# A change to a kernel

A Trainium2 kernel in raw Bass. Each change is traced through the code before it is run; then its result is given, and at the end why.

## The inputs

From the reference program:

~~~python
D_MODEL = 1024
BATCH = 1
SEQ = 1024
DEPTH = 1
EPS = 1e-6
D_CONV = D_MODEL // 2
CONV_K = 3
HEAD_DIM = 64
N_HEADS = (D_MODEL // 2) // HEAD_DIM
N_KV_HEADS = 2
GQA_GROUP = N_HEADS // N_KV_HEADS
D_ATTN = N_HEADS * HEAD_DIM
D_KV = N_KV_HEADS * HEAD_DIM
WINDOW = 128
BLK = 128
D_MIX = D_CONV + D_ATTN
D_IN_PROJ = 3 * D_CONV + D_ATTN + 2 * D_KV
N_EXPERTS = 64
TOP_K = 8
N_GROUPS = 8
TOPK_GROUPS = 4
D_EXPERT = D_MODEL // 4
ROUTED_SCALE = 2.5
MOE_BLK = 128
kernel_name = "hymba_conv_swa_sink_alibi_moe_block"
_drawn_inputs = setup_inputs
def setup_inputs(seed: int = 0) -> dict:
    key = jax.random.key(seed)
    ks = jax.random.split(key, 20)
    f32 = jnp.float32
    nrm = lambda k, shape, scale: jax.random.normal(k, shape, f32) * scale
    gain = lambda k, shape: 1.0 + 0.02 * jax.random.normal(k, shape, f32)
    L = DEPTH
    return {
        "x": jax.random.normal(ks[0], (BATCH, SEQ, D_MODEL), f32),
        "mix_norm_w": gain(ks[1], (L, D_MODEL)),
        "w_in": nrm(ks[2], (L, D_MODEL, D_IN_PROJ), D_MODEL ** -0.5),
        "conv_w": nrm(ks[3], (L, CONV_K, D_CONV), CONV_K ** -0.5),
        "q_norm_w": gain(ks[4], (L, HEAD_DIM)),
        "k_norm_w": gain(ks[5], (L, HEAD_DIM)),
        "sinks": nrm(ks[6], (L, N_HEADS), 0.5),
        "conv_out_norm_w": gain(ks[7], (L, D_CONV)),
        "attn_out_norm_w": gain(ks[8], (L, D_ATTN)),
        "w_out": nrm(ks[9], (L, D_MIX, D_MODEL), D_MIX ** -0.5),
        "ffn_norm_w": gain(ks[10], (L, D_MODEL)),
        "w_router": nrm(ks[11], (L, D_MODEL, N_EXPERTS), D_MODEL ** -0.5),
        "router_bias": nrm(ks[12], (L, N_EXPERTS), 0.01),
        "w_exp_gate": nrm(ks[13], (L, N_EXPERTS, D_MODEL, D_EXPERT), D_MODEL ** -0.5),
        "w_exp_up": nrm(ks[14], (L, N_EXPERTS, D_MODEL, D_EXPERT), D_MODEL ** -0.5),
        "w_exp_down": nrm(ks[15], (L, N_EXPERTS, D_EXPERT, D_MODEL), D_EXPERT ** -0.5),
        "w_sh_gate": nrm(ks[16], (L, D_MODEL, D_EXPERT), D_MODEL ** -0.5),
        "w_sh_up": nrm(ks[17], (L, D_MODEL, D_EXPERT), D_MODEL ** -0.5),
        "w_sh_down": nrm(ks[18], (L, D_EXPERT, D_MODEL), D_EXPERT ** -0.5),
    }
def setup_inputs(seed=0):
    import zlib
    import numpy as np
    out = dict(_drawn_inputs(seed))
    spreads = {}
    factors = {}
    for name, (base, spread) in spreads.items():
        noise = np.random.default_rng([zlib.crc32(name.encode()), seed]).standard_normal(out[name].shape)
        drawn = base * np.exp(spread * noise) if base else spread * noise
        out[name] = __import__('jax').numpy.asarray(drawn.astype(out[name].dtype))
    for name, factor in factors.items():
        out[name] = (out[name] * factor).astype(out[name].dtype)
    return out
~~~

## The kernel

This version passes the check below. Parts that the changes do not touch are left out, as marked.

~~~python
from contextlib import ExitStack
import concourse.bass as bass
from concourse import mybir
F32 = mybir.dt.float32
BF16 = mybir.dt.bfloat16
I32 = mybir.dt.int32
ALU = mybir.AluOpType
ACT = mybir.ActivationFunctionType
AX = mybir.AxisListType
P = 128
EPS = 1e-6
BIG = 1e30
SCALE_ROUTED = 2.5
class Tile:
    def __init__(self, t):
        self.t, self.par, self.buf, self.use = t, t % 2, (t + 1) % 3, t // 3 + 1
        self.rows = slice(t * P, (t + 1) * P)
def hymba_moe(nc, x, mix_norm_w, w_in, conv_w, q_norm_w, k_norm_w, sinks, conv_out_norm_w, attn_out_norm_w,
              w_out, ffn_norm_w, w_router, router_bias, w_exp_gate, w_exp_up, w_exp_down, w_sh_gate, w_sh_up,
              w_sh_down, out):
    S, D = x.shape[1], x.shape[2]
    DC = conv_w.shape[2]
    HD = q_norm_w.shape[1]
    NH = sinks.shape[1]
    DA = NH * HD
    DIN = w_in.shape[2]
    DKV = (DIN - 3 * DC - DA) // 2
    NKV = DKV // HD
    HP = NH // NKV
    NE = w_router.shape[2]
    FE = w_exp_gate.shape[3]
    NG, TOPG, TOPK = 8, 4, 8
    EG = NE // NG
    NT = S // P
    KT = D // P
    FT = FE // P
    assert NT == 8 and KT == 8 and NKV == 2 and DC == DA == 512 and FT == 2
    HB = P // 2
    JMAX = S * TOPK // P + NE // 2
    JT = JMAX + 6
    MIN_JOBS = S * TOPK // P
    ROW = S + HB
    NSLOT = 4
    NSH = NT - 3
    NLATE = NT - NSH
    MERGES = (NSH + 1) // 2
    LATE_SLOT = (NE + 1) % NSLOT
    LATE_LOADS = (NE - NSLOT) // NSLOT + 2
    SLOTW = 3 * KT * FE
    x2, out2 = x[0], out[0]
    mixw_d, convw_d = mix_norm_w[0], conv_w[0]
    with ExitStack() as ctx:
        def sb(name, shape, dt=F32):
            return ctx.enter_context(nc.sbuf_tensor(name, shape, dt))
        def sem(name):
            return ctx.enter_context(nc.semaphore(name))
        u_dram = nc.dram_tensor("u_dram", [S + 2, DC], F32).ap()
        xn_dram = nc.dram_tensor("xn_dram", [S, D], F32).ap()
        xnT_dram = nc.dram_tensor("xnT_dram", [S, D], F32).ap()
        x1_dram = nc.dram_tensor("x1_dram", [S, D], F32).ap()
        table = nc.dram_tensor("slot_table", [NE * ROW, 2], F32).ap()
        psP = ctx.enter_context(nc.psum_tensor("psP", [P, 2, 512], F32))
        psT = ctx.enter_context(nc.psum_tensor("psT", [P, 8, 128], F32))
        psW = ctx.enter_context(nc.psum_tensor("psW", [P, 4, 512], F32))
        WIN = KT * DIN
        wts = sb("wts", [P, WIN + KT * D])
        w_in_sb = wts[:, 0:WIN].rearrange("p (k n) -> p k n", k=KT)
        w_out_sb = wts[:, WIN:WIN + KT * D].rearrange("p (k n) -> p k n", k=KT)
        assert WIN == 3 * SLOTW and KT * D >= SLOTW
        ident = sb("ident", [P, P])
# ... lines 71 to 88 left out
        AREA = 14 * 1024
        area = sb("area", [P, AREA])
        at = [0]
        def cut(words):
            at[0] += words
            assert at[0] <= AREA
            return area[:, at[0] - words:at[0]]
        x_sb = cut(3 * D).rearrange("p (b n) -> p b n", b=3)
        s_sb = cut(NH * 2 * P).rearrange("p (h k) -> p h k", h=NH)
# ... lines 98 to 149 left out
        GUW = KT * FE
# ... lines 151 to 153 left out
        gu1, gu0 = (cut(2 * GUW).rearrange("p (m n) -> p m n", m=2) for _ in range(2))
        hT = [cut(FE).rearrange("p (f n) -> p f n", f=FT) for _ in range(2)]
        base = cut(2 * NE)
        tab_i = cut(JT).bitcast(I32)
        tab_w = cut(JT)
        tabB_i = cut(JT)[0:HB, :].bitcast(I32)
        gu_b = [gu0.rearrange("p m (k f) -> p m k f", k=KT), gu1.rearrange("p m (k f) -> p m k f", k=KT)]
        dn_b = wts[:, NSLOT * SLOTW:NSLOT * SLOTW + FT * D]
        sg, hh = dsq[:, 0:FE], dsq[:, FE:2 * FE]
        xT = [bias[:, b * (NH // 2):(b + 1) * (NH // 2), :].rearrange("p h (a n) -> p (h a) n", n=P) for b in range(2)]
        xT_shared = [uT] + [area[:, o:o + D].rearrange("p (k n) -> p k n", k=KT) for o in (gates_at, gates_at + 2 * DC)] + \
            [xT[0], xT[1]] + [w.rearrange("p (k n) -> p k n", k=KT) for w in
                              (area[:, 2 * D:3 * D], convw[:, :, :].rearrange("p a n -> p (a n)")[:, 0:D], ffnw[:, :])]
        ab = area[:, 5 * D:5 * D + 2 * NLATE * D].rearrange("p (t c n) -> p t c n", t=NLATE, c=2)
        cnt_i = sb("cnt_i", [NE, 2], I32)
        nb_row = sb("nb_row", [NE, P], BF16)
# ... lines 170 to 244 left out
        s_th = sem("th")
        s_hT_ready = sem("hT_ready")
        s_down = sem("down")
        s_y_ready = sem("y_ready")
        s_xT_ready = sem("xT_ready")
        s_idx_cp = sem("idx_cp")
        s_added = [sem("added_out"), sem("added_x1")]
        s_merged = sem("merged")
        s_zero_st = sem("zero_st")
        s_ab = sem("ab_added")
        s_late = sem("late_ready")
        s_late_st = sem("late_st")
        ab_ld = [sem(f"ab_ld{t}") for t in range(NLATE)]
        s_jobs_ld = sem("jobs_ld")
        s_gu_copy = sem("gu_copy")
        s_dn_copy = sem("dn_copy")
        s_x_sq = sem("x_sq")
        x_ld = [sem(f"x_ld{b}") for b in range(3)]
        g_ld = [sem(f"g_ld{b}") for b in range(2)]
        r_ld = [sem(f"xT_ld{b}") for b in range(NT)]
        sh_st = [sem(f"sh_st{b}") for b in range(2)]
        win_ld = [sem(f"win_ld_{g}") for g in ("c", "h", "b", "q", "kv")]
        gu_ld = [sem(f"gu_ld{b}") for b in range(NSLOT)]
        dn_ld = [sem(f"dn_ld{b}") for b in range(NSLOT)]
        carried = {e.engine: sem(f"carried_{n}") for n, e in
                   (("sp", nc.sync), ("pool", nc.gpsimd), ("dve", nc.vector))}
        N_CONST = 11
        GROUPS = [("c", DC, DC), ("h", 2 * DC, DC), ("b", 0, DC), ("q", 3 * DC, DA), ("kv", 3 * DC + DA, 2 * DKV)]
        NGR = len(GROUPS)
        N_RT = NG + 17
        N_SL = 5
        CD = 15
        tiles = [Tile(t) for t in range(NT)]
        def front(step):
            for T in tiles[:-1]:
                N = tiles[T.t + 1]
                NN = tiles[T.t + 2] if T.t + 2 < NT else None
                step(T, N, NN, tiles[T.t - 1] if T.t else None)
        TB, TL = tiles[-2:]
        def side(j):
            return (NSH - j) % 2
        def k_bank(T):
            return 1 - side(0) if T.t == NT - 1 else (NGR * T.t + NGR - 1) % 2
        def shared_place(j):
            return xT_shared[j], r_ld[j]
        def pair_counts(eng, c):
            return (eng.value_load(n_jobs[0:1, 2 + c:3 + c], min_val=MIN_JOBS // 2 - c, max_val=JMAX // 2),
                    eng.value_load(n_jobs[0:1, 4 + c:5 + c], min_val=MIN_JOBS // 4 - c, max_val=JMAX // 4))
        def routed_jobs(eng, c, jobs, counts=None):
            pairs, full = counts or pair_counts(eng, c)
            with eng.Fori(0, full) as i:
                jobs(i * 2, (0, 1))
                jobs(i * 2 + 1, (0, 1))
            two = eng.alloc_register(f"two_{c}")
            eng.reg_load(two, n_jobs[0:1, 6 + c:7 + c])
            with eng.If_ne(two, 0):
                jobs(full * 2, (0, 1))
            one = eng.alloc_register(f"one_{c}")
            eng.reg_load(one, n_jobs[0:1, 8 + c:9 + c])
            with eng.If_ne(one, 0):
                jobs(pairs, (0,))
            return one
        def carry(eng):
            eng.sem_inc(carried[eng.engine], 1)
        def bc(ap, shape):
            return ap.to_broadcast(shape)
        block = ctx.enter_context(nc.Block())
        @block.sync
        def _(sp):
            def load_x(T):
                sp.dma_start(x_sb[:, T.buf], x2[T.rows, :]).then_inc(x_ld[T.buf], 16)
            load_x(tiles[0])
            for g, (_, c0, n) in enumerate(GROUPS):
                sp.dma_start(w_in_sb[:, :, c0:c0 + n], w_in[0].rearrange("(k p) n -> p k n", p=P)[:, :, c0:c0 + n]) \
                  .then_inc(win_ld[g], 16)
                if g == 2:
                    sp.wait_ge(s_const_pool, 15)
            load_x(tiles[1])
            sp.dma_start(w_out_sb, w_out[0].rearrange("(k p) n -> p k n", p=P)).then_inc(s_wout_ld, 16)
            load_x(tiles[2])
            sp.wait_ge(s_const_dve, 6)
            width = NE * ROW // (4 * P)
            sp.dma_start(table.rearrange("(p q j) c -> p q (j c)", p=P, q=4),
                         bc(tabT[:, 0:width, :].rearrange("p j c -> p (j c)").unsqueeze(1), [P, 4, 2 * width])) \
              .then_inc(s_init_st, 16)
            sp.dma_start(u_dram[0:2, :], zrow[:, :]).then_inc(s_init_st, 16)
            sp.wait_ge(s_init_st, 32)
            def shift_u(T):
                sp.wait_ge(s_u_ready, T.t + 1)
                sp.dma_start(u_dram[T.t * P + 2:(T.t + 1) * P + 2, :], u_sb).then_inc(s_u_st, 16)
                sp.wait_ge(s_u_st, (T.t + 1) * 16)
                if T.t:
                    sp.wait_ge(s_conv, T.t * 6)
                sp.dma_start(u1, u_dram[T.t * P + 1:(T.t + 1) * P + 1, :]).then_inc(s_u_ld, 16)
                sp.dma_start(u2, u_dram[T.t * P:(T.t + 1) * P, :]).then_inc(s_u_ld, 16)
            def store_xnT(T):
                sp.wait_ge(s_xnT_ready, T.t + 1)
                sp.dma_start(xnT_dram[T.rows, :], xnT.rearrange("p k n -> p (k n)")).then_inc(s_xnT_st, 16)
# ... lines 343 to 358 left out
            def load_gu(slot, gate, up):
                w = wts[:, slot * SLOTW:slot * SLOTW + 2 * GUW]
                sp.dma_start(w[:, 0:GUW], gate.rearrange("(p k) f -> p (k f)", k=KT)).then_inc(gu_ld[slot], 16)
                sp.dma_start(w[:, GUW:2 * GUW], up.rearrange("(p k) f -> p (k f)", k=KT)).then_inc(gu_ld[slot], 16)
            def load_dn(slot, down):
                w = wts[:, slot * SLOTW + 2 * GUW:(slot + 1) * SLOTW]
                sp.dma_start(w, down.rearrange("(p k) f -> p (k f)", k=FT)).then_inc(dn_ld[slot], 16)
            def load_w(slot, gate, up, down):
                load_gu(slot, gate, up)
                load_dn(slot, down)
            def shared_xT(j):
                buf, ld = shared_place(j)
                sp.dma_start(buf.rearrange("p k n -> p (k n)"), xnT_dram[j * P:(j + 1) * P, :]).then_inc(ld, 16)
            def shared_out(j):
                sp.wait_ge(s_y_ready, j + 1)
                sp.dma_start(out2[j * P:(j + 1) * P, :], ysb[:, side(j)]).then_inc(sh_st[side(j)], 16)
            sp.wait_ge(s_xnT_st, 16 * (NT - 2))
# ... lines 376 to 388 left out
            sp.wait_ge(s_xnT_st, 16 * (NT - 1))
            shared_xT(6)
            sp.wait_ge(s_x1_ready, NT)
            load_w(3, w_exp_gate[0, 2], w_exp_up[0, 2], w_exp_down[0, 2])
            sp.wait_ge(x1_st[TL.par], (TL.t // 2 + 1) * 16)
            sp.wait_ge(s_xn_ready, 3 * NT)
            shared_xT(5)
            store_xnT(TL)
            shared_out(0)
            shared_out(1)
            shared_out(2)
            sp.wait_ge(s_sc_tab, 16 * NT * 8)
            sp.wait_ge(s_xnT_st, 16 * NT)
            sp.wait_ge(s_xn_ready, 3 * NT)
            shared_xT(7)
            for j in range(3, NSH - 1):
                shared_out(j)
            def expert(w, e):
                return w[0, bass.ds(e, 1)].rearrange("a k f -> (a k) f")
            sp.wait_ge(s_down, NSH)
            load_w(0, w_exp_gate[0, 3], w_exp_up[0, 3], w_exp_down[0, 3])
            shared_out(NSH - 1)
            sp.wait_ge(s_n_jobs, 4)
            with sp.Fori(0, (NE - NSLOT) // NSLOT) as i:
                for k in range(NSLOT):
                    e = i * NSLOT + NSLOT + k
                    slot = (k + 1) % NSLOT
                    ended_at = sp.value_load(jend_i[0:1, bass.ds(e - NSLOT, 1)], min_val=0, max_val=JMAX)
                    sp.wait_ge(s_gu, ended_at + NSH)
                    load_gu(slot, expert(w_exp_gate, e), expert(w_exp_up, e))
                    sp.wait_ge(s_down, ended_at + NSH)
                    load_dn(slot, expert(w_exp_down, e))
            ended_at = sp.value_load(jend_i[0:1, NE - NSLOT:NE - NSLOT + 1], min_val=0, max_val=JMAX)
            sp.wait_ge(s_gu, ended_at + NSH)
            load_gu(LATE_SLOT, w_sh_gate[0], w_sh_up[0])
            sp.wait_ge(s_down, ended_at + NSH)
            load_dn(LATE_SLOT, w_sh_down[0])
            n = sp.value_load(n_jobs[0:1, 0:1], min_val=MIN_JOBS, max_val=JMAX)
            for b in range(2):
                sp.wait_ge(s_added[b], n * 16)
            carry(sp)
            sp.wait_ge(s_gu_copy, n + 2)
            for t in range(NLATE):
                r = slice((NSH + t) * P, (NSH + t + 1) * P)
                sp.dma_start(ab[:, t, 0], out2[r, :]).then_inc(ab_ld[t], 16)
                sp.dma_start(ab[:, t, 1], x1_dram[r, :]).then_inc(ab_ld[t], 16)
            for t in range(NLATE):
                sp.wait_ge(s_late, t + 1)
                sp.dma_start(out2[(NSH + t) * P:(NSH + t + 1) * P, :], ab[:, t, 1]).then_inc(s_late_st, 16)
            sp.wait_ge(s_merged, 16 * MERGES)
            sp.wait_ge(s_late_st, 16 * NLATE)
            carry(sp)
        @block.gpsimd
        def _(pool):
            def const(dst, src):
                pool.dma_start(dst, src, allow_slow_non_contiguous=True).then_inc(s_const_ld, 16)
            pool.dma_start(mixw[:, :], mix_norm_w[0].rearrange("(k p) -> p k", p=P),
                           allow_slow_non_contiguous=True).then_inc(s_mixw_ld, 16)
            nc.gpsimd.memset(minus_half[:, :], -0.5).then_inc(s_const_pool, 1)
            nc.gpsimd.memset(ident[:, :], 0.0).then_inc(s_const_pool, 1)
            pool.wait_ge(s_const_pool, 2)
            nc.gpsimd.affine_select(out=ident[:, :], in_=ident[:, :], compare_op=ALU.not_equal, fill=1.0, base=0,
                                    pattern=[[-1, P]], channel_multiplier=1).then_inc(s_const_pool, 1)
            def rsqrt(out_, in_, n, sem_, before):
                pool.wait_ge(sem_, before)
                nc.gpsimd.tensor_tensor(out_, in_, minus_half[:, 0:n], ALU.pow).then_inc(sem_, 1)
            def rsqrt_x(T):
                rsqrt(st_x[:, 2:3], st_x[:, 1:2], 1, s_x_rms, T.t * 2 + 1)
            rsqrt_x(tiles[0])
            const(outw[:, 0:KT // 2], conv_out_norm_w[0].rearrange("(k p) -> p k", p=P))
            const(outw[:, KT // 2:KT], attn_out_norm_w[0].rearrange("(k p) -> p k", p=P))
            for h in range(NKV):
                const(qw[h * HD:(h + 1) * HD, :], q_norm_w[0].rearrange("(p a) -> p a", a=1))
                const(kw[h * HD:(h + 1) * HD, :], k_norm_w[0].rearrange("(p a) -> p a", a=1))
            const(sink[:, :], sinks[0].partition_broadcast(P))
            const(convw[:, :, :].rearrange("p k n -> p (k n)"), conv_w[0].rearrange("k n -> (k n)").partition_broadcast(P))
            const(ffnw[:, :], ffn_norm_w[0].partition_broadcast(P))
            const(rbias[:, :], router_bias[0].partition_broadcast(P))
            const(wr[:, :, :].rearrange("p k n -> p (k n)"), w_router[0].rearrange("(p k) n -> p (k n)", k=KT))
            nc.gpsimd.memset(ones_bf[:, :], 1.0).then_inc(s_const_pool, 1)
            nc.gpsimd.memset(tri_bf[:, :], 1.0).then_inc(s_const_pool, 1)
            nc.gpsimd.memset(upper_bf[:, :], 1.0).then_inc(s_const_pool, 1)
            nc.gpsimd.memset(gtri[:, :, :], 1.0).then_inc(s_const_pool, 1)
            pool.wait_ge(s_const_pool, 7)
            nc.gpsimd.affine_select(out=tri_bf[:, :], in_=tri_bf[:, :], compare_op=ALU.is_gt, fill=0.0, base=0,
                                    pattern=[[1, P]], channel_multiplier=-1).then_inc(s_const_pool, 1)
            nc.gpsimd.affine_select(out=upper_bf[:, 0:NE], in_=upper_bf[:, 0:NE], compare_op=ALU.is_gt, fill=0.0,
# ... lines 476 to 487 left out
            def store(T):
                pool.wait_ge(s_xn_ready, (T.t + 1) * 3)
                pool.dma_start(xn_dram[T.rows, :], xn).then_inc(s_xn_st, 16)
                pool.dma_start(x1_dram[T.rows, :], x_sb[:, T.buf]).then_inc(x1_st[T.par], 16)
            def rsqrt_qk(T):
                rsqrt(st_q[:, 2, :], st_q[:, 1, :], NH + NKV, s_qk_norm, T.t * 8 + 5)
            def rsqrt_yc(T):
                rsqrt(st_y[:, 2, 0:1], st_y[:, 1, 0:1], 1, s_yc_rms, T.t * 2 + 1)
            def rsqrt_ya(T):
                rsqrt(st_y[:, 2, 1:2], st_y[:, 1, 1:2], 1, s_ya_rms, T.t * 2 + 1)
            def rsqrt_xn(T):
                rsqrt(st_n[:, 2:3], st_n[:, 1:2], 1, s_xn_ready, T.t * 3 + 1)
            def scatter_slots(t):
                if t == 0:
                    pool.wait_ge(s_init_st, 32)
                pool.wait_ge(s_slots, N_SL * (t + 1))
                for j in range(8):
                    n = t * 8 + j
                    pool.indirect_dma_start(out=table[:, :],
                                            out_offset=bass.IndirectOffsetOnAxis(ap=slot_i[:, n:n + 1], axis=0),
                                            in_=pay[:, t, j, :], in_offset=None).then_inc(s_sc_tab, 16)
# ... lines 509 to 540 left out
            def gather(j, par, copies):
                pool.wait_ge(s_xg_t, j - (NSH + 1))
                nc.gpsimd.tensor_copy(gidx[:, par:par + 1], tab_i[:, bass.ds(j - NSH, 1)]).then_inc(s_idx_cp, 1)
                pool.wait_ge(s_idx_cp, copies + 1)
                carry(pool)
                pool.indirect_dma_start(out=xg[:, par], out_offset=None, in_=xn_dram[:, :],
                                        in_offset=bass.IndirectOffsetOnAxis(ap=gidx[:, par:par + 1], axis=0),
                                        bounds_check=S - 1, oob_is_err=False).then_inc(g_ld[par], 16)
            def first_gather(r):
                if r >= 2:
                    pool.wait_ge(s_xg_t, r - 1)
                pool.indirect_dma_start(out=xg[:, r % 2], out_offset=None, in_=xn_dram[:, :],
                                        in_offset=bass.IndirectOffsetOnAxis(ap=tab_i[:, r:r + 1], axis=0),
                                        bounds_check=S - 1, oob_is_err=False).then_inc(g_ld[r % 2], 16)
            def scatter(j, par, copies):
                nc.gpsimd.tensor_copy(sidx[0][:, par:par + 1], tab_i[0:HB, bass.ds(j - NSH, 1)]).then_inc(s_idx_cp, 1)
                nc.gpsimd.tensor_copy(sidx[1][:, par:par + 1], tabB_i[:, bass.ds(j - NSH, 1)]).then_inc(s_idx_cp, 1)
                pool.wait_ge(s_idx_cp, copies + 2)
                pool.wait_ge(s_y_ready, j + 1)
                for b in range(2):
                    pool.wait_ge(sh_st[b], 16 * ((NSH + b) // 2))
                for b in range(2):
                    r = slice(b * HB, (b + 1) * HB)
                    pool.wait_ge(s_added[b], (j - NSH) * 16)
                    carry(pool)
                    pool.indirect_dma_start(out=(out2, x1_dram)[b][:, :],
                                            out_offset=bass.IndirectOffsetOnAxis(ap=sidx[b][:, par:par + 1], axis=0),
                                            in_=ysb[r, par], in_offset=None, bounds_check=S - 1,
                                            oob_is_err=False, compute_op=ALU.add).then_inc(s_added[b], 16)
            pool.wait_ge(x1_st[0], 8 * NT)
            pool.wait_ge(x1_st[1], 8 * NT)
            pool.wait_ge(s_zero_st, 16)
            pool.wait_ge(s_tab, 1)
            for r in range(4):
                first_gather(r)
            pool.wait_ge(s_tab, 3)
            pool.wait_ge(s_n_jobs, 4)
            n = pool.value_load(n_jobs[0:1, 0:1], min_val=MIN_JOBS, max_val=JMAX)
            def jobs(i, ks):
                for k in ks:
                    j = i * 2 + (NSH + k)
                    gather(j + 4, k, i * 6 + 3 * k)
                    scatter(j, k, i * 6 + (1 + 3 * k))
            routed_jobs(pool, 0, jobs)
            pool.wait_ge(g_ld[0], ((n + 5) // 2) * 16)
            pool.wait_ge(g_ld[1], ((n + 4) // 2) * 16)
            for b in range(2):
                pool.wait_ge(s_added[b], n * 16)
            carry(pool)
            for a in range(MERGES):
                r = slice(2 * a * P, min(2 * a + 2, NSH) * P)
                pool.dma_start(out2[r, :].rearrange("(p r) n -> p (r n)", r=2),
                               x1_dram[r, :].rearrange("(p r) n -> p (r n)", r=2),
                               accum_op=ALU.add, max_dma_last_dim=8192).then_inc(s_merged, 16)
        @block.tensor
        def _(pe):
            def mm(out_, lhsT, rhs, start, stop):
                return nc.tensor.matmul(out_, lhsT, rhs, start=start, stop=stop)
            def t_x(T):
                pe.wait_ge(x_ld[T.buf], T.use * 16)
                if T.t == 1:
                    pe.wait_ge(s_uT_ready, 1)
                for k in range(KT):
                    i = nc.tensor.transpose(psT[:, k, :], x_sb[:, T.buf, k * P:(k + 1) * P], ident[:, :])
                i.then_inc(s_tx, 1)
            def project(T, g, ks=range(KT)):
                _, c0, n = GROUPS[g]
                bank = (NGR * T.t + g) % 2
                if 0 in ks:
                    if g == 0:
                        pe.wait_ge(s_uT_ready, T.t + 1)
                    if T.t or g >= 2:
                        pe.wait_ge(s_proj_out, T.t * NGR + (g - 1))
                for k in ks:
                    i = mm(psP[:, bank, 0:n], uT[:, k, :], w_in_sb[:, k, c0:c0 + n], k == 0, k == KT - 1)
                if KT - 1 in ks:
                    i.then_inc(s_proj, 1)
            def t_qk(T):
                pe.wait_ge(s_qk_norm, (T.t + 1) * 8)
                for hp in range(HP):
                    nc.tensor.transpose(psW[:, 0, hp * P:(hp + 1) * P], qn[:, hp * P:(hp + 1) * P], ident[:, :])
                nc.tensor.transpose(psP[:, k_bank(T), 2 * P:3 * P], kn[:, :], ident[:, :]).then_inc(s_tqk, 1)
            def scores(T):
                pe.wait_ge(s_qkT, (T.t + 1) * 2)
                if T.t:
                    pe.wait_ge(s_x1_ready, T.t)
                if T.t >= 2:
                    pe.wait_ge(s_pos_ready, T.t - 1)
                for hp in range(HP):
                    for half in range(0 if T.t else 1, 2):
                        for kv in range(NKV):
                            r = slice(kv * HD, (kv + 1) * HD)
                            h = kv * HP + hp
                            o = psW[:, h // 2, ((h % 2) * 2 + half) * P:((h % 2) * 2 + half + 1) * P]
                            i = mm(o, qT[r, hp, :], kT[r, T.par if half else 1 - T.par, :], True, True)
                i.then_inc(s_scores, 1)
            def t_p(T, first, part=None):
                pe.wait_ge(s_exps, (T.t + 1) * 9 if part is None else T.t * 9 + (part + 1) * HP)
                for h in range(NH) if part is None else range(part * HP, (part + 1) * HP):
                    for half in range(1 if first else 0, 2):
                        n = h * 2 + half
                        i = nc.tensor.transpose(psW[:, n // 4, (n % 4) * P:(n % 4 + 1) * P],
                                                s_sb[:, h, half * P:(half + 1) * P], ident[:, :])
                i.then_inc(s_pt_half if part == 0 else s_pt, 1)
            def p_v(T, first, part=None):
                if part == 0:
                    pe.wait_ge(s_pT_half, 1)
                else:
                    pe.wait_ge(s_pT_ready, T.t + 1)
                for h in range(NH) if part is None else range(part * HP, (part + 1) * HP):
                    v = slice(DKV + (h // HP) * HD, DKV + (h // HP + 1) * HD)
                    o = psW[:, 0, h * HD:(h + 1) * HD]
                    if not first:
                        mm(o, pT[:, 2 * h, :], kv_sb[:, 1 - T.par, v], True, False)
                    i = mm(o, pT[:, 2 * h + 1, :], kv_sb[:, T.par, v], first, True)
                if part != 0:
                    i.then_inc(s_pv, 1)
            def t_y(T):
                pe.wait_ge(s_yc_scaled, T.t + 1)
                pe.wait_ge(s_ya_scaled, T.t + 1)
                if T.t:
                    pe.wait_ge(s_xnT_ready, T.t)
                else:
                    pe.wait_ge(s_uT_ready, 2)
                for k in range(KT):
                    i = nc.tensor.transpose(psT[:, k, :], ys[:, k * P:(k + 1) * P], ident[:, :])
                i.then_inc(s_ty, 1)
            def out_project(T, n):
                if n == 0:
                    pe.wait_ge(s_yT_ready, T.t + 1)
                for k in range(KT):
                    i = mm(psW[:, 2 + n, :], yT[:, k, :], w_out_sb[:, k, n * 512:(n + 1) * 512], k == 0, k == KT - 1)
                if n == 1:
                    i.then_inc(s_outproj, 1)
            def t_xn(T):
                pe.wait_ge(s_xn_ready, (T.t + 1) * 3)
                for k in range(KT):
                    i = nc.tensor.transpose(psT[:, k, :], xn[:, k * P:(k + 1) * P], ident[:, :])
                i.then_inc(s_txn, 1)
            def router(T):
                pe.wait_ge(s_xnT_ready, T.t + 1)
                for k in range(KT):
                    i = mm(psW[:, 1, 0:NE], xnT[:, k, :], wr[:, k, :], k == 0, k == KT - 1)
                i.then_inc(s_logits, 1)
            def position(T):
                pe.wait_ge(s_route, (T.t + 1) * N_RT)
                mm(psW[:, 1, 0:NE], ones_bf[:, :], msum[:, T.t, :], True, False)
                mm(psW[:, 1, 0:NE], tri_bf[:, :], m_all[:, T.t, :], False, False)
                mm(psW[:, 1, 0:NE], ones_bf[:, :], eo_bf[:, :], False, True).then_inc(s_position, 1)
            def step(T, N, NN, B):
                first = B is None
                if N:
                    project(N, 0, range(0, 6 if first else KT))
                if first:
                    t_qk(T)
# ... lines 696 to 716 left out
                if N:
                    project(N, 3, range(5 if first else 3, KT))
                    project(N, 4, range(0, 4))
                t_y(T)
                if N:
                    project(N, 4, range(4, KT))
                if first:
                    pe.wait_ge(s_wout_ld, 16)
                out_project(T, 0)
                if N:
                    t_qk(N)
                if B:
                    position(B)
                if NN:
                    t_x(NN)
                out_project(T, 1)
            def t_job(j, par, nth):
                pe.wait_ge(g_ld[par], nth * 16)
                if not (isinstance(j, int) and j == NSH):
                    pe.wait_ge(s_xT_ready, j - NSH)
                for k in range(KT):
                    i = nc.tensor.transpose(psT[:, k, :], xg[:, par, k * P:(k + 1) * P], ident[:, :])
                i.then_inc(s_xg_t, 1)
            def gate_up_late(t, ks):
                buf, ld = shared_place(NSH + t)
                if 0 in ks:
                    pe.wait_ge(ld, 16)
                    pe.wait_ge(gu_ld[LATE_SLOT], 32 * LATE_LOADS)
                    if t >= 2:
                        pe.wait_ge(s_hT_ready, n + (NSH + t - 1))
                w = wts[:, LATE_SLOT * SLOTW:LATE_SLOT * SLOTW + 2 * GUW].rearrange("p (m k f) -> p m k f", m=2, k=KT)
                for k in ks:
                    i = mm(psP[:, t % 2, :].rearrange("p (m f) -> p m f", m=2), buf[:, k, :], w[:, :, k, :], k == 0,
                           k == KT - 1)
                if KT - 1 in ks:
                    i.then_inc(s_gu, 1)
            def t_h_late(j, t):
                pe.wait_ge(s_h_ready, j + (t + 1))
                for f in range(FT):
                    i = nc.tensor.transpose(psP[:, t % 2, f * P:(f + 1) * P], hh[:, f * P:(f + 1) * P], ident[:, :])
                i.then_inc(s_th, 1)
            def down_late(j, t):
                pe.wait_ge(s_hT_ready, j + (t + 1))
                pe.wait_ge(dn_ld[LATE_SLOT], 16 * LATE_LOADS)
                if t == 0:
                    pe.wait_ge(s_y_ready, j)
                else:
                    pe.wait_ge(s_late, t)
                for n in range(2):
                    for f in range(FT):
                        o = LATE_SLOT * SLOTW + 2 * GUW + f * D + n * 512
                        i = mm(psW[:, 2 + n, :], hT[(t + 1) % 2][:, f, :], wts[:, o:o + 512], f == 0, f == FT - 1)
                i.then_inc(s_down, 1)
            def gate_up(j, ks=range(KT)):
                buf, ld = shared_place(j)
                if 0 in ks:
                    pe.wait_ge(ld, 16)
                    if j >= 2:
                        pe.wait_ge(s_hT_ready, j - 1)
                w = wts[:, 0:2 * GUW].rearrange("p (m k f) -> p m k f", m=2, k=KT)
                for k in ks:
                    i = mm(psP[:, side(j), :].rearrange("p (m f) -> p m f", m=2), buf[:, k, :], w[:, :, k, :], k == 0,
                           k == KT - 1)
                if KT - 1 in ks:
                    i.then_inc(s_gu, 1)
            def gate_up_halves(j, par, w0):
                pe.wait_ge(s_xT_ready, j - (NSH - 1))
                pe.wait_ge(s_hT_ready, j - 1)
                pe.wait_ge(s_gu_copy, j - (NSH - 1))
                w = wts[:, bass.ds(w0, 2 * GUW)].rearrange("p (m k f) -> p m k f", m=2, k=KT)
                for k in range(KT):
                    mm(psP[0:HB, par, :].rearrange("p (m f) -> p m f", m=2), xT[par][:, k, 0:HB], w[:, :, k, :], k == 0,
                       k == KT - 1)
                    i = mm(psP[HB:P, par, :].rearrange("p (m f) -> p m f", m=2), xT[par][:, k, HB:P], gu_b[par][:, :, k, :],
                           k == 0, k == KT - 1)
                i.then_inc(s_gu, 1)
            def t_h(j, to):
                pe.wait_ge(s_h_ready, j + 1)
                for f in range(FT):
                    i = nc.tensor.transpose(to[:, f * P:(f + 1) * P], hh[:, f * P:(f + 1) * P], ident[:, :])
                i.then_inc(s_th, 1)
            def down(j, ns=(0, 1)):
                if 0 in ns:
                    pe.wait_ge(s_hT_ready, j + 1)
                    pe.wait_ge(dn_ld[0], 16)
                    if j >= 1:
                        pe.wait_ge(s_y_ready, j)
                for n in ns:
                    for f in range(FT):
                        o = 2 * GUW + f * D + n * 512
                        i = mm(psW[:, 2 + n, :], hT[1 - side(j)][:, f, :], wts[:, o:o + 512], f == 0, f == FT - 1)
                if 1 in ns:
                    i.then_inc(s_down, 1)
            def down_halves(j, w0):
                pe.wait_ge(s_hT_ready, j + 1)
                pe.wait_ge(s_y_ready, j)
                pe.wait_ge(s_dn_copy, j - (NSH - 2))
                for n in range(2):
                    for f in range(FT):
                        o = f * D + n * 512
                        mm(psW[0:HB, 2 + n, :], hT[0][:, f, 0:HB], wts[:, bass.ds(w0 + (2 * GUW + o), 512)], f == 0,
                           f == FT - 1)
                        i = mm(psW[HB:P, 2 + n, :], hT[0][:, f, HB:P], dn_b[:, o:o + 512], f == 0, f == FT - 1)
                i.then_inc(s_down, 1)
            pe.wait_ge(s_const_pool, 3)
# ... lines 822 to 859 left out
            pe.wait_ge(s_pos_ready, NT)
            mm(psW[0:NE, 1, 0:1], msum[:, NT, :], ones_bf[:, 0:1], True, True).then_inc(s_pre_pe, 1)
            gate_up(3, range(1, 4))
            pe.wait_ge(s_post, 4)
            mm(psW[:, 0, 0:2 * NE], nb_row[:, :], upper_bf[:, :], True, True)
            mm(psW[0:NE, 0, 2 * NE:2 * NE + 1], upper_bf[:, NE:2 * NE], nb2[:, 1:2], True, True) \
                .then_inc(s_post_pe, 1)
            gate_up(3, range(4, KT))
            pe.wait_ge(s_post, 6)
            mm(psW[:, 1, 0:2 * JT], ones_bf[0:NE, :], ended[:, :], True, True)
            mm(psW[0:JMAX, 1, 256:258], ended[:, 0:JMAX], nb2[:, :], True, True)
            mm(psW[0:JMAX, 1, 258:260], ended[:, JT:JT + JMAX], nb2[:, :], True, True).then_inc(s_post_pe, 1)
            t_h(2, psP[:, side(2), :])
            down(1)
# ... lines 874 to 889 left out
            def jobs(i, ks):
                for k in ks:
                    r = i * 2 + k
                    was = pe.value_load(ring_i[0:1, bass.ds(r, 1)], min_val=0, max_val=NE)
                    now = pe.value_load(ring_i[0:1, bass.ds(r + 1, 1)], min_val=1, max_val=NE)
                    gate_up_halves(r + NSH, k, (now % NSLOT) * SLOTW)
                    down_halves(r + NSH - 1, (was % NSLOT) * SLOTW)
                    t_job(r + NSH + 2, k, i + 2)
                    t_h(r + NSH, psW[:, 0, :])
# ... lines 899 to 912 left out
        def _(act):
            A = nc.scalar.activation
            def x_square(T):
                act.wait_ge(x_ld[T.buf], T.use * 16)
                A(junk[:, :], x_sb[:, T.buf], ACT.Square, accum_out=st_x[:, 0:1]).then_inc(s_x_sq, 1)
# ... lines 918 to 939 left out
            def read_qk(T):
                act.wait_ge(s_tqk, T.t + 1)
                if T.t:
                    act.wait_ge(s_scores, T.t)
                A(qT.rearrange("p h n -> p (h n)"), psW[:, 0, :], ACT.Copy, scale=qw[:, 0:1]).then_inc(s_qkT, 1)
                A(kT[:, T.par, :], psP[:, k_bank(T), 2 * P:3 * P], ACT.Copy, scale=kw[:, 0:1]).then_inc(s_qkT, 1)
            def exps(T, first):
                a = P if first else 0
                act.wait_ge(s_soft, (T.t + 1) * 5)
                for h in range(NH):
                    A(s_sb[:, h, a:2 * P], s_sb[:, h, a:2 * P], ACT.Exp, bias=st_s[:, 2, h:h + 1],
                      accum_out=st_s[:, 4, h:h + 1]).then_inc(s_exps, 1)
                A(st_s[:, 5, :], st_s[:, 3, :], ACT.Exp).then_inc(s_exps, 1)
            def read_p(T, first):
                act.wait_ge(s_pt, T.t + 1)
                if first:
                    act.wait_ge(s_init_st, 32)
                    act.wait_ge(s_const_dve, CD + 3 + NH)
                    A(pT[:, :, :].rearrange("p (h a) k -> p h a k", a=2)[:, :, 1, :],
                      psW[:, :, :].rearrange("p b (a c k) -> p (b a) c k", a=2, c=2)[:, :, 1, :], ACT.Copy) \
                        .then_inc(s_pT_ready, 1)
                else:
                    act.wait_ge(s_pv, T.t)
                    A(pT.rearrange("p h k -> p (h k)"), psW[:, :, :].rearrange("p b n -> p (b n)"), ACT.Copy) \
                        .then_inc(s_pT_ready, 1)
            def y_conv_square(T):
                act.wait_ge(s_conv, (T.t + 1) * 6)
                A(junk[:, 0:DC], y_conv, ACT.Square, accum_out=st_y[:, 0, 0:1]).then_inc(s_yc_sq, 1)
            def y_conv_scale(T):
                act.wait_ge(s_yc_rms, (T.t + 1) * 2)
                A(y_conv, y_conv, ACT.Copy, scale=st_y[:, 2, 0:1]).then_inc(s_yc_scaled, 1)
            def y_attn_square(T):
                act.wait_ge(s_o_norm, (T.t + 1) * 3)
                A(junk[:, DC:2 * DC], y_attn, ACT.Square, accum_out=st_y[:, 0, 1:2]).then_inc(s_ya_sq, 1)
            def y_attn_scale(T):
                act.wait_ge(s_ya_rms, (T.t + 1) * 2)
                A(y_attn, y_attn, ACT.Copy, scale=st_y[:, 2, 1:2]).then_inc(s_ya_scaled, 1)
            def x1_square(T):
                act.wait_ge(s_x1_ready, T.t + 1)
                A(junk[:, :], x_sb[:, T.buf], ACT.Square, accum_out=st_n[:, 0:1]).then_inc(s_x1_sq, 1)
            def read_xn(T):
                act.wait_ge(s_txn, T.t + 1)
                act.wait_ge(s_outproj, T.t + 1)
                A(xnT, psT[:, :, :], ACT.Copy).then_inc(s_xnT_ready, 1)
            def sigmoid(T):
                act.wait_ge(s_logits, T.t + 1)
                act.wait_ge(s_yT_ready, T.t + 1)
                A(sc[:, :], psW[:, 1, 0:NE], ACT.Sigmoid).then_inc(s_sigm, 1)
# ... lines 988 to 1025 left out
            def silu(j, par):
                act.wait_ge(s_gu, j + 1)
                if not (isinstance(j, int) and j == 0):
                    act.wait_ge(s_h_ready, j)
                A(sg, psP[:, par, 0:FE], ACT.Silu).then_inc(s_silu, 1)
            def read_h(j):
                act.wait_ge(s_th, j + 1)
                if isinstance(j, int) and j < NSH:
                    if j >= 2:
                        act.wait_ge(s_down, j - 1)
                    A(hT[1 - side(j)].rearrange("p f n -> p (f n)"), psP[:, side(j), 0:FE], ACT.Copy).then_inc(s_hT_ready, 1)
                else:
                    act.wait_ge(s_down, j)
                    A(hT[0].rearrange("p f n -> p (f n)"), psW[:, 0, 0:FE], ACT.Copy).then_inc(s_hT_ready, 1)
            def read_y(j, par, static):
                act.wait_ge(s_down, j + 1)
                if static:
                    for b in range(2):
                        act.wait_ge(sh_st[b], 16 * ((NSH + b) // 2))
                else:
                    act.wait_ge(s_added[0], (j - (NSH + 1)) * 16)
                    act.wait_ge(s_added[1], (j - (NSH + 1)) * 16)
                A(ysb[:, par], psW[:, 2:4, :].rearrange("p a n -> p (a n)"), ACT.Copy).then_inc(s_y_ready, 1)
            x1_square(TB)
            exps(TL, False)
# ... lines 1051 to 1078 left out
            def jobs(i, ks):
                for k in ks:
                    j = i * 2 + (NSH + 2 + k)
                    silu(j, k)
                    read_y(j - 1, 1 - k, False)
                    read_h(j)
# ... lines 1085 to 1089 left out
            for t in range(NLATE):
                silu(n_less_2 + (NSH + 2 + t), t % 2)
                act.wait_ge(s_th, n_less_2 + (NSH + 3 + t))
                act.wait_ge(s_down, n_less_2 + (NSH + 1 + t))
                A(hT[(t + 1) % 2].rearrange("p f n -> p (f n)"), psP[:, t % 2, 0:FE], ACT.Copy).then_inc(s_hT_ready, 1)
        @block.vector
        def _(dve):
            V = nc.vector
            def mean_eps(tmp, src, n, sem_):
                V.tensor_scalar(tmp, src, 1.0 / n, EPS, ALU.mult, ALU.add).then_inc(sem_, 1)
# ... lines 1100 to 1129 left out
            def x_rms(T):
                dve.wait_ge(s_x_sq, T.t + 1)
                mean_eps(st_x[:, 1:2], st_x[:, 0:1], D, s_x_rms)
            def read_uT(T):
                dve.wait_ge(s_tx, T.t + 1)
                if T.t:
                    dve.wait_ge(s_proj, T.t * NGR)
                V.tensor_tensor(uT, psT[:, :, :], bc(mixw[:, :].unsqueeze(2), [P, KT, P]), ALU.mult) \
                 .then_inc(s_uT_ready, 1)
            def u_mul(T):
                dve.wait_ge(s_proj_out, T.t * NGR + 2)
                V.tensor_tensor(u_sb, c_sb, h_sb, ALU.mult).then_inc(s_u_ready, 1)
# ... lines 1142 to 1153 left out
            def conv_gate(T):
                dve.wait_ge(s_conv, T.t * 6 + 5)
                dve.wait_ge(s_proj_out, T.t * NGR + 3)
                if T.t:
                    dve.wait_ge(s_ty, T.t)
                V.tensor_tensor(y_conv, u2, b_sb, ALU.mult).then_inc(s_conv, 1)
            def y_conv_rms(T):
                dve.wait_ge(s_yc_sq, T.t + 1)
                mean_eps(st_y[:, 1, 0:1], st_y[:, 0, 0:1], DC, s_yc_rms)
# ... lines 1163 to 1187 left out
            def soft_a(T, first):
                a = P if first else 0
                dve.wait_ge(s_scores, T.t + 1)
                if not first:
# ... lines 1192 to 1196 left out
            def soft_b(T, first):
                a = P if first else 0
                b = T.t * 5
                dve.wait_ge(s_soft, b + 1)
# ... lines 1201 to 1219 left out
            def y_attn_rms(T):
                dve.wait_ge(s_ya_sq, T.t + 1)
                mean_eps(st_y[:, 1, 1:2], st_y[:, 0, 1:2], DA, s_ya_rms)
            def read_yT(T):
                dve.wait_ge(s_ty, T.t + 1)
                if T.t:
                    dve.wait_ge(s_logits, T.t)
                    dve.wait_ge(s_xnT_st, T.t * 16)
                V.tensor_tensor(yT, psT[:, :, :], bc(outw[:, :].unsqueeze(2), [P, KT, P]), ALU.mult) \
                 .then_inc(s_yT_ready, 1)
            def x1_add(T):
                dve.wait_ge(s_outproj, T.t + 1)
                V.tensor_tensor(x_sb[:, T.buf], psW[:, 2:4, :].rearrange("p a n -> p (a n)"), x_sb[:, T.buf], ALU.add) \
                 .then_inc(s_x1_ready, 1)
            def xn_rms(T):
                dve.wait_ge(s_x1_sq, T.t + 1)
                if T.t:
                    dve.wait_ge(s_txn, T.t)
                    dve.wait_ge(s_xn_st, T.t * 16)
                mean_eps(st_n[:, 1:2], st_n[:, 0:1], D, s_xn_ready)
            def xn_scale(T):
                dve.wait_ge(s_xn_ready, T.t * 3 + 2)
                V.scalar_tensor_tensor(out=xn.rearrange("t (k p) -> t p k", k=KT),
                                       in0=x_sb[:, T.buf].rearrange("t (p k) -> t p k", k=KT), scalar=st_n[:, 2:3],
                                       in1=ffnw[:, :].rearrange("t (p k) -> t p k", k=KT), op0=ALU.mult,
                                       op1=ALU.mult).then_inc(s_xn_ready, 1)
# ... lines 1246 to 1248 left out
                def done(i, wait=True):
                    i.then_inc(s_route, 1)
                    n[0] += 1
                    if wait:
                        dve.wait_ge(s_route, b + n[0])
# ... lines 1254 to 1283 left out
            def read_pos(T):
                dve.wait_ge(s_position, T.t + 1)
                V.scalar_tensor_tensor(out=addr[:, :], in0=psW[:, 1, 0:NE], scalar=1.0,
                                       in1=m_all[:, T.t, :], op0=ALU.add,
                                       op1=ALU.mult).then_inc(s_pos_ready, 1)
# ... lines 1289 to 1346 left out
            def read_xT(j, par):
                dve.wait_ge(s_xg_t, j - (NSH - 1))
                dve.wait_ge(s_gu, j - 1)
                V.tensor_copy(xT[par], psT[:, :, :]).then_inc(s_xT_ready, 1)
            def h_mul(j, par, w):
                dve.wait_ge(s_silu, j + 1)
                if not (isinstance(j, int) and j == 0):
                    dve.wait_ge(s_th, j)
                V.scalar_tensor_tensor(out=hh.rearrange("t (f p) -> t p f", f=FT),
                                       in0=sg.rearrange("t (p f) -> t p f", f=FT), scalar=w,
                                       in1=psP[:, par, FE:2 * FE].rearrange("t (p f) -> t p f", f=FT),
                                       op0=ALU.mult, op1=ALU.mult).then_inc(s_h_ready, 1)
            front(step)
            def read_tab():
                dve.wait_ge(s_tab_t, 1)
                V.tensor_copy(tab_i, psW[:, 1, 0:JT]).then_inc(s_tab, 1)
                V.tensor_copy(tab_w, psW[:, 1, P:P + JT]).then_inc(s_tab, 1)
                V.tensor_copy(tabB_i, psW[0:HB, 1, 2 * P:2 * P + JT]).then_inc(s_tab, 1)
            def read_shared(j, par):
                dve.wait_ge(s_down, j + 1)
                if j >= 2:
                    dve.wait_ge(sh_st[par], 16 * (j // 2))
                V.tensor_copy(ysb[:, par], psW[:, 2:4, :].rearrange("p a n -> p (a n)")).then_inc(s_y_ready, 1)
            def loaded(ld, e, n):
                for sl in range(NSLOT):
                    loads = (e + (NSLOT - sl)) // NSLOT
                    dve.wait_ge(ld[sl], (loads + (1 >> loads)) * n)
            def copy_gu(r, par):
                e = dve.value_load(ringB_i[0:1, bass.ds(r, 1)], min_val=1, max_val=NE)
                loaded(gu_ld, e, 32)
                V.tensor_copy(gu_b[par].rearrange("p m k f -> p m (k f)"),
                              wts[:, bass.ds((e % NSLOT) * SLOTW, 2 * GUW)].rearrange("p (m n) -> p m n", m=2)) \
                 .then_inc(s_gu_copy, 1)
            def copy_dn(r):
                e = dve.value_load(ringB_i[0:1, bass.ds(r, 1)], min_val=1, max_val=NE)
                dve.wait_ge(s_down, r + NSH)
                loaded(dn_ld, e, 16)
                V.tensor_copy(dn_b, wts[:, bass.ds((e % NSLOT) * SLOTW + 2 * GUW, FT * D)]).then_inc(s_dn_copy, 1)
            x1_add(TB)
            xn_rms(TB)
# ... lines 1387 to 1453 left out
            V.scalar_tensor_tensor(out=n_jobs[:, 6:8], in0=n_jobs[:, 4:6], scalar=-2.0, in1=n_jobs[:, 2:4],
                                   op0=ALU.mult, op1=ALU.add).then_inc(s_n_jobs, 1)
            V.scalar_tensor_tensor(out=n_jobs[:, 8:10], in0=n_jobs[:, 2:4], scalar=-2.0, in1=n_jobs[:, 0:2],
                                   op0=ALU.mult, op1=ALU.add).then_inc(s_n_jobs, 1)
            dve.wait_ge(s_post_pe, 5)
            h_mul(3, side(3), one_col[:, 0:1])
            read_shared(1, side(1))
            h_mul(4, side(4), one_col[:, 0:1])
            read_tab()
            read_shared(2, side(2))
            dve.wait_ge(s_gu, 3)
            dve.wait_ge(s_xnT_st, 16 * NT)
            copy_gu(0, 0)
            read_xT(NSH, 0)
            read_shared(3, side(3))
            dve.wait_ge(dn_ld[0], 16)
            V.tensor_copy(dn_b, wts[:, 2 * GUW:2 * GUW + FT * D]).then_inc(s_dn_copy, 1)
            read_xT(NSH + 1, 1)
            dve.wait_ge(s_xn_st, 16 * NT)
            copy_gu(1, 1)
            h_mul(NSH, 0, tab_w[:, 0:1])
            read_shared(NSH - 1, side(NSH - 1))
            read_xT(NSH + 2, 0)
            copy_dn(0)
            copy_gu(2, 0)
            h_mul(NSH + 1, 1, tab_w[:, 1:2])
            read_xT(NSH + 3, 1)
            copy_dn(1)
            copy_gu(3, 1)
            def jobs(i, ks):
                for k in ks:
                    r = i * 2 + (2 + k)
                    h_mul(r + NSH, k, tab_w[:, bass.ds(r, 1)])
                    copy_dn(r)
                    read_xT(r + (NSH + 2), k)
                    copy_gu(r + 2, k)
            routed_jobs(dve, 1, jobs)
            less_2 = dve.value_load(n_jobs[0:1, 1:2], min_val=MIN_JOBS - 2, max_val=JMAX - 2)
            def late_out(t):
                dve.wait_ge(ab_ld[t], 32)
                V.tensor_tensor(ab[:, t, 0], ab[:, t, 0], ab[:, t, 1], ALU.add).then_inc(s_ab, 1)
                dve.wait_ge(s_ab, t + 1)
                dve.wait_ge(s_down, less_2 + (NSH + 3 + t))
                V.tensor_tensor(ab[:, t, 1], psW[:, 2:4, :].rearrange("p a n -> p (a n)"), ab[:, t, 0], ALU.add) \
                 .then_inc(s_late, 1)
            for t in range(NLATE):
                h_mul(less_2 + (NSH + 2 + t), t % 2, one_col[:, 0:1])
                if t:
                    late_out(t - 1)
            late_out(NLATE - 1)
_INS = ["x", "mix_norm_w", "w_in", "conv_w", "q_norm_w", "k_norm_w", "sinks", "conv_out_norm_w", "attn_out_norm_w",
        "w_out", "ffn_norm_w", "w_router", "router_bias", "w_exp_gate", "w_exp_up", "w_exp_down", "w_sh_gate",
        "w_sh_up", "w_sh_down"]
def kernel(**inputs):
    import numpy as _np
    import concourse.bacc as _bacc
    from concourse import mybir as _mybir
    from concourse.bass_utils import run_bass_kernel_spmd as _run
    nc = _bacc.Bacc("TRN2", target_bir_lowering=False, num_devices=1)
    arrays, args = {}, []
    for name in _INS:
        a = _np.ascontiguousarray(inputs[name])
        arrays[f"in_{name}_dram"] = a
        args.append(nc.dram_tensor(f"in_{name}_dram", a.shape, _mybir.dt.from_np(a.dtype), kind="ExternalInput").ap())
    shape = inputs["x"].shape
    args.append(nc.dram_tensor("out_0_dram", shape, _mybir.dt.from_np(_np.dtype("float32")),
                               kind="ExternalOutput").ap())
    hymba_moe(nc, *args)
    r = _run(nc, [arrays], core_ids=[0])
    return r.results[0]["out_0_dram"]
~~~

## The check

Each version is built for the chip and then run in the instruction-level simulator with its race detector on. The run must end, and the outputs must be finite and agree with the reference within bounds. A version can fail by a data race, a semaphore race, a deadlock, NaN or inf, wrong values, a read of memory that it has not written, or a refusal by the build. The simulator fills memory that was never written with NaN and refuses most reads of bytes that still belong to an earlier tile.

## Change 1, to the kernel above

~~~diff
--- before.py
+++ after.py
@@ -285,6 +285,8 @@
             return (NSH - j) % 2
         def k_bank(T):
             return 1 - side(0) if T.t == NT - 1 else (NGR * T.t + NGR - 1) % 2
+        def late_bank(t):
+            return 2 * ((t + 1) % 2)
         def shared_place(j):
             return xT_shared[j], r_ld[j]
         def pair_counts(eng, c):
@@ -429,6 +431,8 @@
             carry(sp)
             sp.wait_ge(s_gu_copy, n + 2)
             for t in range(NLATE):
+                if t == 1:
+                    sp.wait_ge(s_merged, 16 * (MERGES - 1))
                 r = slice((NSH + t) * P, (NSH + t + 1) * P)
                 sp.dma_start(ab[:, t, 0], out2[r, :]).then_inc(ab_ld[t], 16)
                 sp.dma_start(ab[:, t, 1], x1_dram[r, :]).then_inc(ab_ld[t], 16)
@@ -587,6 +591,7 @@
             for b in range(2):
                 pool.wait_ge(s_added[b], n * 16)
             carry(pool)
+            pool.wait_ge(ab_ld[0], 32)
             for a in range(MERGES):
                 r = slice(2 * a * P, min(2 * a + 2, NSH) * P)
                 pool.dma_start(out2[r, :].rearrange("(p r) n -> p (r n)", r=2),
@@ -758,14 +763,13 @@
             def down_late(j, t):
                 pe.wait_ge(s_hT_ready, j + (t + 1))
                 pe.wait_ge(dn_ld[LATE_SLOT], 16 * LATE_LOADS)
-                if t == 0:
-                    pe.wait_ge(s_y_ready, j)
-                else:
-                    pe.wait_ge(s_late, t)
+                pe.wait_ge(s_y_ready, j)
+                if t >= 2:
+                    pe.wait_ge(s_late, t - 1)
                 for n in range(2):
                     for f in range(FT):
                         o = LATE_SLOT * SLOTW + 2 * GUW + f * D + n * 512
-                        i = mm(psW[:, 2 + n, :], hT[(t + 1) % 2][:, f, :], wts[:, o:o + 512], f == 0, f == FT - 1)
+                        i = mm(psW[:, late_bank(t) + n, :], hT[(t + 1) % 2][:, f, :], wts[:, o:o + 512], f == 0, f == FT - 1)
                 i.then_inc(s_down, 1)
             def gate_up(j, ks=range(KT)):
                 buf, ld = shared_place(j)
@@ -1494,7 +1498,7 @@
                 V.tensor_tensor(ab[:, t, 0], ab[:, t, 0], ab[:, t, 1], ALU.add).then_inc(s_ab, 1)
                 dve.wait_ge(s_ab, t + 1)
                 dve.wait_ge(s_down, less_2 + (NSH + 3 + t))
-                V.tensor_tensor(ab[:, t, 1], psW[:, 2:4, :].rearrange("p a n -> p (a n)"), ab[:, t, 0], ALU.add) \
+                V.tensor_tensor(ab[:, t, 1], psW[:, late_bank(t):late_bank(t) + 2, :].rearrange("p a n -> p (a n)"), ab[:, t, 0], ALU.add) \
                  .then_inc(s_late, 1)
             for t in range(NLATE):
                 h_mul(less_2 + (NSH + 2 + t), t % 2, one_col[:, 0:1])
~~~

### Trace

1. The hunks in order.
- New helper `late_bank(t)` returns `2 * ((t + 1) % 2)`: a psW bank number.
- sync queue: before the loads of late tile 1, `sp.wait_ge(s_merged, 16 * (MERGES - 1))`.
- gpsimd queue: before the merge loop, `pool.wait_ge(ab_ld[0], 32)`.
- tensor queue, `down_late`: every t waits `s_y_ready` at j, t >= 2 also waits `s_late` at t - 1, and the output moves to psW banks `late_bank(t) + n`.
- vector queue, `late_out`: reads psW banks `late_bank(t)` and the one after it.

2. Numbers: NT = 8, so NSH = 5 and NLATE = 3. MERGES = (5 + 1) // 2 = 3. JMAX = 64 + 32 = 96, JT = 102. `late_bank` gives 2 for t = 0, 0 for t = 1 and 2 for t = 2, so the pairs are banks 2-3, 0-1 and 2-3. psW has four banks of 512 fp32, and each matmul output is one bank, so the shapes stay legal. The helper is defined in the outer scope before either engine block uses it. The loop variable `n` in `down_late` is local to that function and does not disturb the outer `n`.

3. Does late tile 1 overwrite live data in bank 0? The users of bank 0 near the end are `t_h(r + NSH, psW[:, 0, :])` and ACT's `A(hT[0]..., psW[:, 0, 0:FE], ACT.Copy).then_inc(s_hT_ready, 1)`. `down_late(j, 1)` begins with `pe.wait_ge(s_hT_ready, j + (t + 1))`, and the late counts are numbered from n + NSH, so it waits until the copies of all routed jobs and of late tiles 0 and 1 have counted. The last routed bank-0 read lies behind that wait. Bank 1 held the table matmuls, which DVE's `read_tab` emptied before the routed loop. `s_hT_ready` for any late tile depends on h_mul results that DVE makes after them. Both banks are free.

4. Is the removal of `s_late` at t too loose for banks 2-3? For t = 0 the remaining wait is `s_y_ready` at j, which covers ACT's `read_y` of the last routed job, as before. For t = 2 the wait is `s_late` at 1: `late_out(0)` has then read banks 2-3. For t = 1 no earlier late reader uses banks 0-1. While DVE reads 2-3 for tile 0, PE may write 0-1, and while DVE reads 0-1 for tile 1, PE may write 2-3. The PSUM rules put collisions on one bank and quadrant, and these are different banks.

5. The old `s_late` waits might also have held back hT or hh. hT is `hT[(t + 1) % 2]`: slots 1, 0, 1. ACT writes slot 1 for t = 2 after `act.wait_ge(s_down, n_less_2 + (NSH + 1 + t))`, which is n + NSH + 1, so late down 0 has finished. For t = 1 the value is n + NSH, so all routed downs have read hT[0]. hh is rewritten by `h_mul` only after `dve.wait_ge(s_th, j)`. psP bank 0 for t = 2 is guarded by `s_hT_ready` at n + NSH + 1. None of these needed `s_late`.

6. Can `late_out` read its bank before it is filled? It waits `s_down` at less_2 + NSH + 3 + t = n + NSH + 1 + t, which is the increment of `down_late(t)`. The write and read use the same `late_bank(t)`. The accumulation starts with `f == 0` and each bank holds one group at a time. The match holds for t = 0, 1 and 2.

7. Does the new pair of waits between sync and gpsimd form a cycle? Sync issues the two loads of t = 0 before its `s_merged` wait, because that wait stands under `t == 1`. Those loads bring `ab_ld[0]` to 32 and need only `s_added` and `s_gu_copy` at n + 2. The prologue makes four copies and the jobs r = 2 to n - 1 make n - 2 more, so n + 2 arrives. Gpsimd then passes, issues merges, and `s_merged` rises. There is no cycle. `ab_ld[0]` at 32 is the full count of both loads.

8. What does `s_merged` at 16 * 2 = 32 identify? Gpsimd issues three merges back to back:
`accum_op=ALU.add, max_dma_last_dim=8192).then_inc(s_merged, 16)`
with a = 0, 1, 2 on rows 0-255, 256-511 and 512-639. No wait stands between them, so all three can be in flight on one semaphore, whose total is 48. The intended meaning of 32 is that two merges are complete. The Trainium skill's page on DMA says that each DMA runs on up to 16 engines which each post +1 as they finish, that completion is not FIFO per issuing engine, and that DMAs in flight sharing a semaphore can fill an earlier count. So 32 can be met by merges 0 and 1, by 0 and 2, by 1 and 2, or by a mixture of parts, for example 12 + 10 + 10.

9. Could something printed order merge 2 behind merge 0 or 1? The gpsimd loop has the `ab_ld[0]` wait before all three issues and no wait between them. `carry(pool)` also precedes them. The wait on sync is not on the issuing engine and holds back no merge. The old program waited on `s_merged` only at `16 * MERGES` = 48, which names every increment and therefore has one meaning. The intermediate value is new and ambiguous on every schedule in which the three issues are unordered, which is always.

10. Would data be harmed by it? The loads after the wait read `out2` and `x1_dram` rows 768-895 for t = 1 and 896-1023 for t = 2, while the merges touch rows 0-639. No bytes overlap, so the values stay right and there is no data race. The defect lies in the wait itself: several different sets of increments can satisfy it.

11. Does another printed line use a partial count over concurrent DMAs and close this? `x1_st`, `sh_st`, `ab_ld`, `g_ld` and `x_ld` are split per parity, tile or buffer. `s_added[b]` has a wait for the earlier count before each new scatter. `s_init_st` is waited at its whole 32 after two stores. None gives an order for `s_merged`.

12. Ranking. The bank change, the relaxed PE waits and the gpsimd wait close. What remains is `sp.wait_ge(s_merged, 16 * (MERGES - 1))`, a partial count of three unordered DMA increments. The forecast is that the race detector reports a semaphore race at this wait, with finite and correct values otherwise. The doubt is whether the detector treats same-queue completions as ordered.

Verdict before the run: it fails with a semaphore race (chance of passing: 8 in 100).

### Result

The version failed with a semaphore race.

~~~text
SemaphoreRace: SP (I-348) waits for semaphore $172 merged >= 32, which can be met by Pool (I-1176) (incremented it to 16), Pool (I-1177) (incremented it to 32) and also by Pool (I-1177) (incremented it to 32), Pool (I-1178) (incremented it to 48): on hardware the wait may pass after either.
~~~

## Trying a fix

Step 8 found it: SP (I-348) waits for merged >= 32 while Pool's I-1176, I-1177 and I-1178 are the three unordered merges. Merges 0 and 1 need counts apart from merge 2; one semaphore per merge gives that and leaves all three in flight together.

~~~diff
--- before.py
+++ after.py
@@ -250,5 +250,5 @@
         s_idx_cp = sem("idx_cp")
         s_added = [sem("added_out"), sem("added_x1")]
-        s_merged = sem("merged")
+        s_merged = [sem(f"merged{a}") for a in range(MERGES)]
         s_zero_st = sem("zero_st")
         s_ab = sem("ab_added")
@@ -433,5 +433,6 @@
             for t in range(NLATE):
                 if t == 1:
-                    sp.wait_ge(s_merged, 16 * (MERGES - 1))
+                    for a in range(MERGES - 1):
+                        sp.wait_ge(s_merged[a], 16)
                 r = slice((NSH + t) * P, (NSH + t + 1) * P)
                 sp.dma_start(ab[:, t, 0], out2[r, :]).then_inc(ab_ld[t], 16)
@@ -440,5 +441,6 @@
                 sp.wait_ge(s_late, t + 1)
                 sp.dma_start(out2[(NSH + t) * P:(NSH + t + 1) * P, :], ab[:, t, 1]).then_inc(s_late_st, 16)
-            sp.wait_ge(s_merged, 16 * MERGES)
+            for a in range(MERGES):
+                sp.wait_ge(s_merged[a], 16)
             sp.wait_ge(s_late_st, 16 * NLATE)
             carry(sp)
@@ -597,5 +599,5 @@
                 pool.dma_start(out2[r, :].rearrange("(p r) n -> p (r n)", r=2),
                                x1_dram[r, :].rearrange("(p r) n -> p (r n)", r=2),
-                               accum_op=ALU.add, max_dma_last_dim=8192).then_inc(s_merged, 16)
+                               accum_op=ALU.add, max_dma_last_dim=8192).then_inc(s_merged[a], 16)
         @block.tensor
         def _(pe):
~~~

Each merge semaphore receives exactly one increment of 16, so every wait at 16 names one DMA and nothing else can meet it. The early waits cover merges 0 and 1, the final ones all three. The cost is two more semaphores; 256 exist and the message shows number 172. The remaining risks are a left-out use of s_merged, which is unlikely, and a second fault in the bank change, which the trace's steps 3 to 6 argue against. Chance of passing: 88 in 100.

The patched version passed the check.

The run confirms that one semaphore per merge removes the ambiguity, and that no left-out line needed the single `s_merged`, which the forecast had guessed; the patched version was not run on a chip. The patch cures the fault. Merges 0 and 1 still gate the loads of late tile 1 and merge 2 stays free, so no overlap and no part of the change is given up. The bank change and the gpsimd wait were not tested alone.

## Why change 1 failed

The deciding rule is in the Trainium skill's page on DMA: the engines of a DMA finish independently, completion is not FIFO per issuing engine, and DMAs in flight that share a semaphore can fill an earlier count. Before the change the only printed wait on `s_merged` was for the full `16 * MERGES`, which needs every increment.

On a chip the wait could pass early, but the printed code shows no damage: the loads behind it touch rows 768 to 1023, the merges rows 0 to 639.

The trace in hindsight. Steps 8 and 9 decided it, and they hold. The counts hold when recomputed: 32 of 48 for the wait, n + 2 for `s_gu_copy`, n + NSH + 1 + t for `s_down`. Step 3's claim that late counts start from n + NSH rests partly on left-out lines, since the calls of `down_late` are not printed. The result settles the doubt of step 12: the checker does not order the increments of these three merges, though they come from one queue. The patched version leaves the bank change and the gpsimd wait in place, which agrees with steps 3 to 7 as far as the simulator goes.

To carry over. When a change adds a wait for part of a semaphore's total, look at each increment that the wait does not count. It is safe if it is ordered after the wait, or after the increments that the wait counts. If it is ordered after neither, as merge 2 was here, it can stand in for a counted one, even where the bytes read next are unaffected.
